# A change to a kernel

A Trainium2 kernel in Tile for eight cores. Each change is traced through the code before it is run; then its result is given, and at the end why.

## The inputs

From the reference program:

~~~python
D_MODEL = 1024
BATCH = 1
SEQ = 512
DEPTH = 1
N_META = 16
BLOCK_Q = 128
DIFF_HEADS = 8
DIFF_HEAD_DIM = 64
DIFF_V_DIM = 2 * DIFF_HEAD_DIM
DIFF_QK = DIFF_HEADS * 2 * DIFF_HEAD_DIM
DIFF_WIDTH = DIFF_HEADS * DIFF_V_DIM
SB_HEADS = 16
SB_HEAD_DIM = 64
SB_WIDTH = SB_HEADS * SB_HEAD_DIM
IN_SIZES = [DIFF_QK, DIFF_QK, DIFF_WIDTH, DIFF_WIDTH,
            SB_WIDTH, SB_WIDTH, SB_WIDTH, SB_WIDTH,
            D_MODEL, D_MODEL]
IN_OFFSETS = [int(v) for v in np.cumsum(IN_SIZES)[:-1]]
N_IN = int(sum(IN_SIZES))
DN_ALPHA = (2.0 * DEPTH) ** 0.25
DN_BETA = (8.0 * DEPTH) ** -0.25
LN_EPS = 1e-5
RMS_EPS = 1e-5
kernel_name = 'hybrid_diffattn_stickbreaking_gated_merge'
_drawn_inputs = setup_float32
def setup_float32(seed: int = 0) -> dict:
    key = jax.random.key(0)
    ks = jax.random.split(key, 14)
    f32 = jnp.float32
    x = jax.random.normal(ks[0], (BATCH, SEQ, D_MODEL), f32)
    meta_tokens = jax.random.normal(ks[1], (N_META, D_MODEL), f32)
    emb_ln_g = 1.0 + 0.02 * jax.random.normal(ks[2], (D_MODEL,), f32)
    emb_ln_b = 0.02 * jax.random.normal(ks[3], (D_MODEL,), f32)
    col_scale = np.concatenate([np.full((n,), DN_BETA if i in (2, 6) else 1.0, np.float32)
                                for i, n in enumerate(IN_SIZES)])
    w_in = jax.random.normal(ks[4], (DEPTH, D_MODEL, N_IN), f32) * (D_MODEL ** -0.5) * jnp.asarray(col_scale)
    b_gate = 0.01 * jax.random.normal(ks[5], (DEPTH, 2, D_MODEL), f32)
    diff_lambda = 0.1 * jax.random.normal(ks[6], (DEPTH, 4, DIFF_HEAD_DIM), f32)
    diff_subln_g = 1.0 + 0.02 * jax.random.normal(ks[7], (DEPTH, DIFF_V_DIM), f32)
    w_br_diff = jax.random.normal(ks[8], (DEPTH, DIFF_WIDTH, D_MODEL), f32) * (DIFF_WIDTH ** -0.5) * DN_BETA
    w_br_sb = jax.random.normal(ks[9], (DEPTH, SB_WIDTH, D_MODEL), f32) * (SB_WIDTH ** -0.5) * DN_BETA
    w_out = jax.random.normal(ks[10], (DEPTH, D_MODEL, D_MODEL), f32) * (D_MODEL ** -0.5) * DN_BETA
    ln_g = 1.0 + 0.02 * jax.random.normal(ks[11], (DEPTH, D_MODEL), f32)
    ln_b = 0.02 * jax.random.normal(ks[12], (DEPTH, D_MODEL), f32)
    return {'x': x, 'meta_tokens': meta_tokens, 'emb_ln_g': emb_ln_g, 'emb_ln_b': emb_ln_b,
            'w_in': w_in, 'b_gate': b_gate, 'diff_lambda': diff_lambda, 'diff_subln_g': diff_subln_g,
            'w_br_diff': w_br_diff, 'w_br_sb': w_br_sb, 'w_out': w_out, 'ln_g': ln_g, 'ln_b': ln_b}
def setup_float32(seed=0):
    import zlib
    import numpy as np
    out = dict(_drawn_inputs(seed))
    spreads = {}
    factors = {'meta_tokens': 4.293,
     'emb_ln_g': 2.765,
     'emb_ln_b': 2.734,
     'b_gate': 34.679,
     'diff_lambda': 5.519,
     'diff_subln_g': 34.807,
     'ln_g': 7.984,
     'ln_b': 8.168}
    for name, (base, spread) in spreads.items():
        noise = np.random.default_rng([zlib.crc32(name.encode()), seed]).standard_normal(out[name].shape)
        drawn = base * np.exp(spread * noise) if base else spread * noise
        out[name] = __import__('jax').numpy.asarray(drawn.astype(out[name].dtype))
    for name, factor in factors.items():
        out[name] = (out[name] * factor).astype(out[name].dtype)
    return out
def setup_inputs():
    return {k: jnp.asarray(v).astype(jnp.bfloat16) for k, v in setup_float32(0).items()}
~~~

## The kernel

This version passes the check below.

~~~python
import numpy as np
import ml_dtypes
from concourse import mybir, bass
from concourse.libnrt import PhysicalAddress
from concourse.replica_groups import get_dma_mask_from_physical, logical_to_physical_core_id
AF = mybir.ActivationFunctionType
ALU = mybir.AluOpType
bf = mybir.dt.bfloat16
f32 = mybir.dt.float32
f32r = mybir.dt.float32r
EPS = 1e-5
ALPHA = 2.0 ** 0.25
NEG = -1e30
GROUPS = [list(range(8))]
Q0 = [max(0, 128 * j - 16) for j in range(5)]
NC = [512 - q for q in Q0]
OFF = [0, 512, 912, 1184, 1328]
def input_shard_spec():
    return {}
def _consts():
    p = np.arange(128)
    ident = np.eye(128, dtype=np.float32)
    negtri = -(p[:, None] >= p[None, :]).astype(np.float32)
    grp = 0.125 * (p[:, None] // 8 == p[None, :] // 8).astype(np.float32)
    blob = np.concatenate([ident, negtri, grp], axis=1).astype(ml_dtypes.bfloat16)
    same = (p[:, None] % 64 == p[None, :] % 64).astype(np.float32)
    fold = (0.5 * same).astype(np.float32)
    slopes = 2.0 ** (-8.0 * np.arange(1, 9) / 8)
    return blob, fold, slopes.astype(np.float32)[:, None]
def gather_route(node, to, frm):
    d = logical_to_physical_core_id(to, node, trn_type="TRN2")
    f = logical_to_physical_core_id(frm, node, trn_type="TRN2")
    return PhysicalAddress.from_phys(d), get_dma_mask_from_physical(f, d)
def kernel(tc, ins, outs):
    nc = tc.nc
    out = outs[0]
    x = ins["x"]
    pid = nc.partition_id()
    blob_h, fold_h, slope_h = _consts()
    blob_d = nc.inline_tensor(blob_h, name="cblob")
    fold_d = nc.inline_tensor(fold_h, name="cfold")
    slope_d = nc.inline_tensor(slope_h, name="cslope")
    import contextlib
    es = contextlib.ExitStack()
    ET = mybir.EngineType
    with es:
        es.enter_context(nc.allow_non_contiguous_dma(reason="column blocks"))
        es.enter_context(nc.allow_low_precision(reason="sums of squares, rounded once"))
        sb = es.enter_context(tc.sbuf_pool(name="sb", bufs=1))
        wk = es.enter_context(tc.sbuf_pool(name="wk", bufs=3))
        w2 = es.enter_context(tc.sbuf_pool(name="w2", bufs=2))
        sm = es.enter_context(tc.sbuf_pool(name="sm", bufs=8))
        pp = es.enter_context(tc.psum_pool(name="pp", bufs=8))
        def pt():
            return pp.tile([128, 512], f32, name="p")
        def ptb():
            return pp.tile([128, 1024], bf, name="p")
        xt = [sb.tile([128, 1024], bf, name=f"x{j}") for j in range(4)]
        x4 = sb.tile([128, 128], bf, name="x4")
        blob = sb.tile([128, 384], bf, name="blob")
        rows = sb.tile([16, 128], bf, name="rows")
        rows2 = sb.tile([3, 128], bf, name="rows2")
        nc.gpsimd.dma_start(out=xt[0][0:16, :], in_=ins["meta_tokens"][:, :])
        nc.sync.dma_start(out=xt[1][:, :], in_=x[0, 112:240, :])
        nc.scalar.dma_start(out=xt[0][16:128, :], in_=x[0, 0:112, :])
        nc.sync.dma_start(out=xt[2][:, :], in_=x[0, 240:368, :])
        nc.scalar.dma_start(out=xt[3][:, :], in_=x[0, 368:496, :])
        nc.sync.dma_start(out=x4[:], in_=x[0, 496:512, :].rearrange("r (k p) -> (r k) p", p=128))
        nc.gpsimd.dma_start(out=blob[:], in_=blob_d[:, :])
        nc.gpsimd.dma_start(out=rows[0:8, :], in_=ins["emb_ln_g"].rearrange("(k p) -> k p", p=128))
        nc.gpsimd.dma_start(out=rows[8:16, :], in_=ins["emb_ln_b"].rearrange("(k p) -> k p", p=128))
        ident = blob[:, 0:128]
        wv_ = ins["w_in"][0].rearrange("(k p) (b c) -> p k b c", p=128, b=10)
        wblk = {}
        def load_w(b):
            t = sb.tile([128, 8, 128], bf, name=f"w{b}")
            nc.sync.dma_start(out=t[:], in_=wv_[:, :, b, bass.ds(pid * 128, 128)])
            wblk[b] = t
        load_w(4)
        load_w(5)
        load_w(0)
        load_w(1)
        wvt = sb.tile([128, 8, 2, 128], bf, name="wvt")
        nc.sync.dma_start(out=wvt[:, :, 1, :], in_=wv_[:, :, 6, bass.ds(pid * 128, 128)])
        nc.sync.dma_start(out=wvt[:, :, 0, :], in_=wv_[:, :, 2, bass.ds(pid * 128, 128)])
        nc.sync.dma_start(out=rows2[0:1, :], in_=ins["diff_subln_g"][:, :])
        nc.sync.dma_start(out=rows2[1:3, :], in_=ins["b_gate"][0, :, bass.ds(pid * 128, 128)])
        Bt = sb.tile([128, 528], f32, name="Bt")
        slope = sb.tile([128, 1], f32, name="slope")
        nc.sync.dma_start(out=slope[:], in_=slope_d[bass.ds(pid, 1), :].to_broadcast([128, 1]))
        load_w(3)
        xr = sb.tile([128, 512], bf, name="xr")
        rowg = {}
        def load_row(nm):
            v = ins[nm] if len(ins[nm].shape) == 1 else ins[nm][0]
            rowg[nm] = sb.tile([128, 512], bf, name="r" + nm)
            nc.sync.dma_start(out=rowg[nm][:], in_=v.rearrange("(h c) -> h c", h=2).unsqueeze(1).to_broadcast([2, 64, 512]))
        for h in range(2):
            nc.sync.dma_start(out=xr[64 * h:64 * h + 64, :], in_=x[0, bass.ds(pid * 64, 64), 512 * h:512 * h + 512])
        lp = sb.tile([128, 4, 64], bf, name="lp")
        nc.sync.dma_start(out=lp[:], in_=ins["diff_lambda"][0:1].to_broadcast([128, 4, 64]))
        load_w(7)
        fold = sb.tile([128, 128], f32, name="fold")
        nc.sync.dma_start(out=fold[:], in_=fold_d[:, :])
        load_row("emb_ln_g")
        load_row("emb_ln_b")
        load_w(8)
        load_row("ln_g")
        load_row("ln_b")
        load_w(9)
        wtail = {}
        for nm in ("w_br_sb", "w_br_diff", "w_out"):
            t = sb.tile([128, 8, 2, 514] if nm == "w_out" else [128, 8, 1024], bf, name="t" + nm)
            wtail[nm] = t
        def load_tail(nm):
            src = ins[nm][0].rearrange("(k p) c -> p k c", p=128)
            for hh in range(2):
                ksl = slice(4 * hh, 4 * hh + 4)
                if nm == "w_out":
                    for h in range(2):
                        nc.sync.dma_start(out=wtail[nm][:, ksl, h, 2:514], in_=src[:, ksl, 512 * h:512 * h + 512])
                else:
                    nc.sync.dma_start(out=wtail[nm][:, ksl, :], in_=src[:, ksl, :])
        load_tail("w_br_sb")
        load_tail("w_br_diff")
        load_tail("w_out")
        hT = sb.tile([128, 8, 528], bf, name="hT")
        mhalf = sb.tile([128, 1], f32, name="mhalf")
        m1 = sb.tile([128, 128], f32, name="m1")
        grp = sb.tile([128, 128], f32, name="grp")
        negtri = sb.tile([128, 128], f32r, name="negtri")
        negones = sb.tile([128, 128], f32r, name="negones")
        def rsqrt_pool(dst, src, n=128, neg=False):
            e = sm.tile([128, 1], f32, name="rsq")
            nc.gpsimd.tensor_scalar(e[:n], src, -1.0 if neg else 1.0, EPS, op0=ALU.mult, op1=ALU.add)
            nc.gpsimd.tensor_tensor(dst, e[:n], mhalf[:n], op=ALU.pow)
        warm = sb.tile([128, 512], bf, name="warm")
        epst = sb.tile([128, 1], f32, name="epst")
        nc.vector.memset(epst[:], EPS)
        nc.vector.memset(warm[:], 0.0)
        wact = sb.tile([128, 1], bf, name="wact")
        oa = [sb.tile([128, 8, 256], bf, name=f"oa{q}") for q in range(2)]
        for q in range(2):
            nc.vector.memset(oa[q][:], 0.0)
        es.enter_context(tc.manual_schedule(engines={ET.DVE, ET.Activation, ET.Pool, ET.PE}))
        if True:
            nc.gpsimd.memset(mhalf[:], -0.5)
            nc.gpsimd.memset(m1[:], -1.0)
            nc.gpsimd.tensor_copy(negones[:], m1[:])
            nc.scalar.activation(wact[:], warm[:, 0:1], AF.Softplus)
            wp = pt()
            mean, rstd = {}, {}
            junk = sb.tile([128, 1024], bf, name="junk")
            def stats_dve(j, between=None):
                st = sm.tile([128, 2, 6], f32, name="st")
                nc.vector.bn_stats(st[:, 0, :], xt[j][:, 0:512])
                nc.vector.bn_stats(st[:, 1, :], xt[j][:, 512:1024])
                if between:
                    between()
                mv = sm.tile([128, 2], f32, name="mv")
                nc.vector.bn_aggr(mv[:], st[:].rearrange("p a b -> p (a b)"))
                mean[j] = mv[:, 0:1]
                rstd[j] = sm.tile([128, 1], f32, name="rs")
                rsqrt_pool(rstd[j][:], mv[:, 1:2])
            asum = {}
            def stats_act(j):
                asum[j] = sm.tile([128, 2], f32, name="as")
                nc.scalar.activation(junk[:], xt[j][:], AF.Identity, scale=1.0 / 1024, accum_out=asum[j][:, 0:1])
                nc.scalar.activation(junk[:], xt[j][:], AF.Square, scale=1.0 / 32, accum_out=asum[j][:, 1:2])
            def stats_fin(j):
                m2 = asum[j]
                nv = sm.tile([128, 1], f32, name="nv")
                nc.vector.scalar_tensor_tensor(nv[:], m2[:, 0:1], m2[:, 0:1], m2[:, 1:2], op0=ALU.mult, op1=ALU.subtract)
                mean[j] = m2[:, 0:1]
                rstd[j] = sm.tile([128, 1], f32, name="rs")
                rsqrt_pool(rstd[j][:], nv[:], neg=True)
            xh = {}
            def apply(j):
                xh[j] = sb.tile([128, 1024], bf, name=f"xh{j}")
                nc.vector.tensor_scalar(xh[j][:], xt[j][:], mean[j], rstd[j][:], op0=ALU.subtract, op1=ALU.mult)
            tp = {}
            GRP = (1, 0, 0, 1)
            BK = [(0, 0), (1, 0), (0, 1), (1, 1), (0, 2), (1, 2), (0, 3), (1, 3)]
            def warmup(n):
                for _ in range(n):
                    nc.tensor.matmul(wp[:], lhsT=warm[:, 0:128], rhs=warm[:], start=True, stop=True)
            def transp(j):
                g = GRP[j]
                if g not in tp:
                    tp[g] = (ptb(), ptb())
                for k in range(8):
                    b, o = BK[k]
                    o = 256 * o + 128 * (j // 2)
                    nc.tensor.transpose(tp[g][b][:, o:o + 128], xh[j][:, 128 * k:128 * k + 128], ident)
            def evac(g, k):
                b, o = BK[k]
                src = tp[g][b][:, 256 * o:256 * o + 256]
                dst = hT[:, k, 0:512].rearrange('p (a c) -> p a c', c=128)[:, 1 - g:3 + g:1 + 2 * g, :]
                src = src.rearrange('p (a c) -> p a c', c=128)
                if b == 1:
                    nc.scalar.activation(dst, src, AF.Identity, bias=cols[:, 8 + k:9 + k], scale=cols[:, k:k + 1])
                else:
                    nc.vector.tensor_scalar(dst, src, cols[:, k:k + 1], cols[:, 8 + k:9 + k], op0=ALU.mult, op1=ALU.add)
            def mm(*a, **k):
                return lambda: nc.tensor.matmul(*a, **k)
            def emit(ops):
                for o in ops:
                    o()
            def mix(long, short):
                n, m, i = len(long), len(short), 0
                for j, o in enumerate(long):
                    o()
                    while i < m and (i + 1) * n <= (j + 1) * m:
                        short[i]()
                        i += 1
                emit(short[i:])
            def proj_ops(w, pieces, dst_ps):
                return [mm(dst_ps[:, d:d + c1 - c0], lhsT=w[:, k, :], rhs=hT[:, k, c0:c1], start=(k == 0), stop=(k == 7))
                        for (c0, c1, d) in pieces for k in range(8)]
            def projT(w, pieces, dst_ps, ks=range(8)):
                for (c0, c1, d) in pieces:
                    for k in ks:
                        nc.tensor.matmul(dst_ps[:, d:d + c1 - c0], lhsT=w[:, k, :], rhs=hT[:, k, c0:c1], start=(k == 0), stop=(k == 7))
            QF, KF, KC = (16, 528, 0), (0, 512, 0), (512, 528, 0)
            QA, QB, KA, KB = [(128, 384, 112)], [(16, 128, 0), (384, 528, 368)], [(128, 384, 128)], [(0, 128, 0), (384, 512, 384)]
            cols = sb.tile([128, 16], f32, name="cols")
            st4 = sm.tile([128, 6], f32, name="st4")
            mv4 = sm.tile([128, 2], f32, name="mv4")
            m4 = sm.tile([128, 2], f32, name="m4")
            nv4 = sm.tile([128, 1], f32, name="nv4")
            rs4 = sm.tile([128, 1], f32, name="rs4")
            xh4 = sb.tile([128, 128], bf, name="xh4")
            t4 = sb.tile([128, 16, 8], f32, name="t4")
            warmup(14)
            stats_act(0)
            stats_dve(1)
            nc.gpsimd.tensor_copy(grp[:], blob[:, 256:384])
            stats_act(3)
            stats_dve(2)
            misc = ptb()
            rowp = misc[:, 0:16]
            nc.tensor.transpose(rowp, rows[:, :], ident[:16, :16])
            apply(1)
            transp(1)
            nc.vector.bn_stats(st4[:], x4[:])
            stats_fin(0)
            nc.vector.tensor_copy(cols[:], rowp)
            nc.vector.bn_aggr(mv4[:], st4[:])
            xh[2] = sb.tile([128, 1024], bf, name="xh2")
            for hf in range(2):
                hs = slice(512 * hf, 512 * hf + 512)
                nc.vector.tensor_scalar(xh[2][:, hs], xt[2][:, hs], mean[2], rstd[2][:], op0=ALU.subtract, op1=ALU.mult)
            nc.vector.scalar_tensor_tensor(mv4[:, 1:2], mv4[:, 0:1], mv4[:, 0:1], mv4[:, 1:2], op0=ALU.mult, op1=ALU.add)
            warmup(1)
            transp(2)
            pk2 = pt()
            ps4 = pk2[:, 64:66]
            nc.tensor.matmul(ps4, lhsT=grp[:], rhs=mv4[:], start=True, stop=True)
            apply(0)
            evac(0, 1)
            evac(0, 0)
            nc.vector.tensor_copy(m4[:], ps4)
            stats_fin(3)
            nc.vector.scalar_tensor_tensor(nv4[:], m4[:, 0:1], m4[:, 0:1], m4[:, 1:2], op0=ALU.mult, op1=ALU.subtract)
            rsqrt_pool(rs4[:], nv4[:], neg=True)
            nc.gpsimd.tensor_copy(negtri[:], blob[:, 128:256])
            transp(0)
            pq, pk = pt(), pt()
            for k in range(2, 8):
                evac(0, k)
            projT(wblk[4], QA, pq)
            apply(3)
            nc.vector.tensor_scalar(xh4[:], x4[:], m4[:, 0:1], rs4[:], op0=ALU.subtract, op1=ALU.mult)
            projT(wblk[5], KA, pk, range(4))
            transp(3)
            tp4 = misc[:, 128:256]
            nc.tensor.transpose(tp4, xh4[:], ident)
            projT(wblk[5], KA, pk, range(4, 8))
            nc.vector.tensor_tensor(t4[:], tp4.rearrange("p (r k) -> p r k", k=8), cols[:, 0:8].unsqueeze(1).to_broadcast([128, 16, 8]), op=ALU.mult)
            evac(1, 1)
            evac(1, 0)
            nc.vector.tensor_tensor(hT[:, :, 512:528].rearrange("p k r -> p r k"), t4[:], cols[:, 8:16].unsqueeze(1).to_broadcast([128, 16, 8]), op=ALU.add)
            pqd = pt()
            projT(wblk[0], QA, pqd)
            for k in range(2, 8):
                evac(1, k)
            projT(wblk[5], KB, pk)
            projT(wblk[5], [KC], pk2)
            projT(wblk[4], QB, pq)
            projT(wblk[0], QB, pqd)
        qd = sb.tile([128, 512], f32r, name="qd")
        kd = sb.tile([128, 528], f32r, name="kd")
        qs = sb.tile([128, 512], f32r, name="qs")
        ks = sb.tile([128, 640], f32r, name="ks")
        nc.gpsimd.tensor_scalar(ks[:, 528:640], m1[:, 0:112], 0.0, None, op0=ALU.mult)
        nc.gpsimd.iota(Bt[:], pattern=[[1, 528]], base=0, channel_multiplier=0, allow_small_or_imprecise_dtypes=True)
        nc.scalar.activation(Bt[:], Bt[:], AF.Copy, scale=slope[:])
        nc.vector.tensor_copy(ks[:, 0:512], pk[:])
        nc.scalar.activation(qs[:], pq[:], AF.Copy, scale=0.125)
        nc.vector.tensor_copy(ks[:, 512:528], pk2[:, 0:16])
        nc.gpsimd.affine_select(out=Bt[:, 384:528], in_=Bt[:, 384:528], pattern=[[-1, 144]],
                                compare_op=ALU.is_ge, fill=NEG, base=16, channel_multiplier=1)
        identr = sb.tile([128, 128], f32r, name="identr")
        nc.gpsimd.tensor_copy(identr[:], ident)
        nc.vector.tensor_scalar(qd[:], pqd[:], 0.125, None, op0=ALU.mult)
        zt = [[None, None] for _ in range(3)]
        def zcols(j, h, c0=0, c1=None):
            c1 = NC[j] if c1 is None else c1
            base = OFF[j] - OFF[2] if j >= 2 else 0
            return zt[min(j, 2)][h][:, base + c0:base + c1]
        spt = sb.tile([128, 2, 1344], f32r, name="spt")
        aT = sb.tile([128, 2, 1344], bf, name="aT")
        G = {3: spt[:, :, OFF[4]:OFF[4] + 16]}
        for j in (0, 1, 2):
            G[j] = sb.tile([128, 2, NC[j + 1]], f32r, name=f"G{j}")
        def causal(t, j):
            n = min(128, NC[j])
            v = t[:, :, OFF[j]:OFF[j] + n]
            nc.gpsimd.affine_select(out=v, in_=v, pattern=[[0, 2], [1, n]], compare_op=ALU.is_ge, fill=0.0,
                                    base=15 if j == 0 else -1, channel_multiplier=-1)
        def sums(j):
            if j in (1, 2, 3):
                src = spt[:, :, OFF[j]:OFF[j] + NC[j]]
                nc.vector.tensor_copy(G[j - 1][:, :, 0:128], src[:, :, 0:128])
                nc.vector.tensor_tensor(G[j - 1][:, :, 128:NC[j]], src[:, :, 128:NC[j]], G[j][:, :, :], op=ALU.add)
        SO, SN, JS = [0, 512, 912], [512, 400, 432], [(0,), (1,), (4, 3, 2)]
        for i in (2, 1, 0):
            zt[i] = [pt(), pt()]
            for j in JS[i]:
                for h in range(2):
                    hs = slice(64 * h, 64 * h + 64)
                    nc.tensor.matmul(zcols(j, h), lhsT=ks[hs, 128 * j:128 * j + 128], rhs=qs[hs, Q0[j]:512],
                                     start=(j in (0, 1, 4)), stop=False, skip_group_check=True)
            for h in range(2):
                nc.scalar.activation(spt[:, h, SO[i]:SO[i] + SN[i]], zt[i][h][:, 0:SN[i]], AF.Softplus)
            for j in JS[i]:
                causal(spt, j)
                sums(j)
        def prefix_ops(i):
            ops = []
            for j in JS[i]:
                for h in range(2):
                    ops.append(mm(zcols(j, h), lhsT=negtri[:], rhs=spt[:, h, OFF[j]:OFF[j] + NC[j]],
                                  start=False, stop=(j == 4), skip_group_check=True))
            for j in JS[i]:
                if j < 4:
                    for h in range(2):
                        ops.append(mm(zcols(j, h, 128 if j else 112), lhsT=negones[:], rhs=G[j][:, h, :],
                                      start=False, stop=True, skip_group_check=True))
            return ops
        def prefix(i, ops=None):
            emit(prefix_ops(i) if ops is None else ops)
            for h in range(2):
                nc.scalar.activation(aT[:, h, SO[i]:SO[i] + SN[i]], zt[i][h][:, 0:SN[i]], AF.Exp)
            for j in JS[i]:
                causal(aT, j)
        vt = sb.tile([128, 5, 256], bf, name="vt")
        vd, vs = vt[:, :, 0:128], vt[:, :, 128:256]
        def values(j, eng, short=()):
            p = pt()
            mix([mm(p[:, 0:256], lhsT=hT[:, k, 128 * j:128 * j + 128], rhs=wvt[:, k, :, :].rearrange("p a b -> p (a b)"),
                    start=(k == 0), stop=(k == 7)) for k in range(8)], list(short))
            if eng is nc.scalar:
                nc.scalar.copy(vt[:, j, :], p[:, 0:256])
            else:
                nc.vector.tensor_copy(vt[:, j, :], p[:, 0:256])
        def values_last(p):
            return p, [mm(p[:, 16 * a_:16 * a_ + 16], lhsT=wvt[:, k, a_, :], rhs=hT[:, k, 512:528], start=(k == 0), stop=(k == 7))
                       for a_ in range(2) for k in range(8)]
        def values_last1(p):
            v4 = sb.tile([128, 32], bf, name="v4")
            nc.vector.tensor_copy(v4[:], p[:, 0:32])
            return v4
        def values_last2(v4):
            p = ptb()
            for a_ in range(2):
                nc.tensor.transpose(p[:16, 128 * a_:128 * a_ + 128], v4[:, 16 * a_:16 * a_ + 16], ident)
            nc.tensor.transpose(p[:, 256:259], rows2[:, :], ident[:3, :3])
            nc.vector.tensor_copy(vt[:16, 4, :], p[:16, 0:256])
            nc.vector.tensor_scalar(sg4[:], p[:, 256:257], 0.4, None, op0=ALU.mult)
            nc.vector.tensor_scalar(hb[:], p[:, 257:259], 0.5, None, op0=ALU.mult)
        ex = {nm: sb.tile([128, 8, 66 if nm == "md" else 64], bf, name="x" + nm) for nm in ("ys", "md", "ms", "yd")}
        cc = es.enter_context(tc.collective(replica_groups=GROUPS, shared_outs=[t[:] for t in ex.values()] + [t[:] for t in oa], sems=8))
        sem = dict(zip(list(ex) + [(0, 0), (0, 1), (1, 0), (1, 1)], cc.sems))
        inc = {}
        def send(nm, src):
            inc[nm] = cc.remote_dma_broadcast_einops(ex[nm][:], src[:].rearrange("p (s f) -> p s f", s=8), remote_sem=sem[nm], rearrange="R p S f -> S p R f")
        def recv(nm):
            cc.wait_inc(sem[nm], inc[nm], acquire=[ex[nm][:]])
        def fold_stats(src):
            st = sm.tile([128, 6], f32, name="fst")
            nc.vector.bn_stats(st[:], src)
            mv = sm.tile([128, 2], f32, name="fmv")
            nc.vector.bn_aggr(mv[:], st[:])
            nc.vector.scalar_tensor_tensor(mv[:, 1:2], mv[:, 0:1], mv[:, 0:1], mv[:, 1:2], op0=ALU.mult, op1=ALU.add)
            return mv
        def fold_mm(mv):
            ps = pt()
            return ps, [mm(ps[:, 0:2], lhsT=fold[:], rhs=mv[:], start=True, stop=True)]
        def fold_rows(ps):
            md = sm.tile([128, 2], f32, name="fmd")
            nc.vector.tensor_copy(md[:], ps[:, 0:2])
            nv = sm.tile([128, 1], f32, name="fvv")
            nc.vector.scalar_tensor_tensor(nv[:], md[:, 0:1], md[:, 0:1], md[:, 1:2], op0=ALU.mult, op1=ALU.subtract)
            rs = sm.tile([128, 1], f32, name="frs")
            rsqrt_pool(rs[:], nv[:], neg=True)
            return md, rs
        Ex, nmx, Px, ssx, rcx, ATx, yx, rrx = ({} for _ in range(8))
        def S_mm(i):
            L = 144 + 128 * i
            qsl = slice(128 * i, 128 * i + 128)
            lo = max(0, L - 512)
            S0 = [pt(), pt()] if lo else None
            S = [pt(), pt()]
            ops = []
            if lo:
                for c in range(2):
                    ops.append(mm(S0[c][:, 0:16], lhsT=qd[64 * c:64 * c + 64, qsl], rhs=kd[64 * c:64 * c + 64, 0:lo], start=True, stop=True))
            for c in range(2):
                ops.append(mm(S[c][:, 0:L - lo], lhsT=qd[64 * c:64 * c + 64, qsl], rhs=kd[64 * c:64 * c + 64, lo:L], start=True, stop=True))
            return L, lo, S0, S, ops
        def S_max(i, L, lo, S0, S, ops=None):
            for c in range(2):
                E = Ex[i, c] = w2.tile([128, 528], f32, name=f"E{c}")
                nm = nmx[i, c] = sm.tile([128, 1], f32, name="nm")
                init = 3.0e38
                if lo:
                    nm0 = sm.tile([128, 1], f32, name="nm0")
                    nc.vector.tensor_tensor_reduce(out=E[:, 0:lo], in0=S0[c][:, 0:16], in1=Bt[:, 528 - L:528 - L + lo], scale=-1.0, scalar=init,
                                                   op0=ALU.add, op1=ALU.min, accum_out=nm0[:])
                    init = nm0[:]
                nc.vector.tensor_tensor_reduce(out=E[:, lo:L], in0=S[c][:, 0:L - lo], in1=Bt[:, 528 - L + lo:528], scale=-1.0, scalar=init,
                                               op0=ALU.add, op1=ALU.min, accum_out=nm[:])
        def S_exp(i):
            L = 144 + 128 * i
            for c in range(2):
                Px[i, c] = wk.tile([128, 528], bf, name=f"P{c}")
                ssx[i, c] = sm.tile([128, 1], f32, name="ss")
                nc.scalar.activation(Px[i, c][:, 0:L], Ex[i, c][:, 0:L], AF.Exp, bias=nmx[i, c][:], scale=-1.0, accum_out=ssx[i, c][:])
        def dg(i):
            L = 144 + 128 * i
            r0 = rcx[i] = sm.tile([128, 2], f32, name="r0")
            t = sm.tile([128, 1], f32, name="tt")
            nc.vector.reciprocal(r0[:, 1:2], ssx[i, 1][:])
            nc.vector.reciprocal(r0[:, 0:1], ssx[i, 0][:])
            nc.vector.scalar_tensor_tensor(t[:], r0[:, 1:2], ssx[i, 0][:], nlam[:], op0=ALU.mult, op1=ALU.mult)
            nc.vector.scalar_tensor_tensor(Px[i, 0][:, 0:L], Px[i, 1][:, 0:L], t[:], Px[i, 0][:, 0:L], op0=ALU.mult, op1=ALU.add)
            nc.vector.tensor_scalar(r0[:, 1:2], r0[:, 0:1], 128.0 ** -0.5, None, op0=ALU.mult)
        def C(i):
            nt = i + 2
            ATx[i] = AT = w2.tile([128, 640], bf, name="AT")
            at = pt()
            yx[i] = y = pt()
            for j in range(nt):
                n = 128 if j < nt - 1 else 16
                o = at[:n, 128 * j:128 * j + 128] if j < nt - 1 else y[:n, 128:256]
                nc.tensor.matmul(o, lhsT=Px[i, 0][:, 128 * j:128 * j + n], rhs=ident, start=True, stop=True)
            w = 128 * (nt - 1)
            if i in (3, 1):
                nc.scalar.copy(AT[:, 0:w], at[:, 0:w])
                nc.vector.tensor_copy(AT[:16, w:w + 128], y[:16, 128:256])
            else:
                nc.vector.tensor_copy(AT[:, 0:w], at[:, 0:w])
                nc.scalar.copy(AT[:16, w:w + 128], y[:16, 128:256])
        def AV_ops(i):
            nt = i + 2
            ns = [128] * (nt - 1) + [16]
            return [mm(yx[i][:, 0:128], lhsT=ATx[i][:n, 128 * j:128 * j + 128], rhs=vd[:n, j, :], start=(j == 0), stop=(j == nt - 1))
                    for j, n in enumerate(ns)]
        def AV(i, ops=None):
            emit(AV_ops(i) if ops is None else ops)
            y = yx[i]
            jk = w2.tile([128, 128], bf, name="jk")
            ssq = sm.tile([128, 1], f32, name="ssq")
            nc.scalar.activation(jk[:], y[:, 0:128], AF.Square, scale=rcx[i][:, 1:2], accum_out=ssq[:])
            rrx[i] = sm.tile([128, 1], f32, name="rr")
            rsqrt_pool(rrx[i][:], ssq[:])
        YdT = sb.tile([128, 512], bf, name="YdT")
        def yn_(i):
            rrx[i, "yn"] = yn = wk.tile([128, 128], bf, name="yn")
            nc.vector.tensor_scalar(yn[:], yx[i][:, 0:128], rcx[i][:, 0:1], rrx[i][:], op0=ALU.mult, op1=ALU.mult)
        def T(i):
            qsl = slice(128 * i, 128 * i + 128)
            yt = ptb()
            nc.tensor.transpose(yt[:, 0:128], rrx[i, "yn"][:], ident)
            nc.vector.scalar_tensor_tensor(YdT[:, qsl], yt[:, 0:128], sg4[:], g2d[:, qsl], op0=ALU.mult, op1=ALU.mult)
        def tanh_of(b, short=()):
            p = pt()
            mix(proj_ops(wblk[b], [QF], p), list(short))
            return p, gate_act(p)
        sgm = {}
        def gate_act(p, bias=None):
            th = w2.tile([128, 512], f32, name="th")
            nc.scalar.activation(th[:], p[:], AF.Tanh, bias=0.0 if bias is None else bias, scale=0.5)
            return th
        wsum = sb.tile([128, 1], f32, name="wsum")
        def m_send(g, nm, extra=None):
            t_, th = g
            w = 66 if extra is not None else 64
            sgm[nm] = sg = sb.tile([128, 8, w], bf, name=f"sg{t_}")
            nc.vector.tensor_scalar(sg[:, :, 0:64], th[:].rearrange("p (s f) -> p s f", s=8), 0.5, 0.5, op0=ALU.mult, op1=ALU.add)
            if extra is not None:
                m = extra[:].unsqueeze(2).to_broadcast([128, 8, 1])
                nc.vector.tensor_copy(sg[:, :, 64:65], m)
                nc.vector.tensor_tensor(sg[:, :, 65:66], m, sg[:, :, 64:65], op=ALU.subtract)
            sg = sg[:].rearrange("p s f -> p (s f)")
            send(nm, sg)
        lpp = sb.tile([128, 2, 64], f32, name="lpp")
        lps = sb.tile([128, 2], f32, name="lps")
        sg4 = sb.tile([128, 1], f32, name="sg4")
        hb = sb.tile([128, 2], f32, name="hb")
        lpe = sb.tile([128, 2], f32, name="lpe")
        nlam = sb.tile([128, 1], f32, name="nlam")
        hr = w2.tile([128, 512], f32, name="th")
        hrr = sb.tile([128, 514], f32r, name="hrr")
        hsum = sm.tile([128, 1], f32, name="hsum")
        pk = pt()
        kops = proj_ops(wblk[1], [KF], pk)
        p2 = prefix_ops(2)
        emit(kops[:3])
        mix(kops[3:], p2[:8])
        nc.vector.tensor_copy(kd[:, 0:512], pk[:])
        pk2 = pt()
        projT(wblk[1], [KC], pk2)
        nc.vector.tensor_copy(kd[:, 512:528], pk2[:, 0:16])
        prefix(2, p2[8:])
        mvr = fold_stats(xr[:])
        nc.vector.tensor_tensor(lpp[:, 0, :], lp[:, 0, :], lp[:, 1, :], op=ALU.mult)
        nc.vector.tensor_tensor(lpp[:, 1, :], lp[:, 2, :], lp[:, 3, :], op=ALU.mult)
        nc.vector.reduce_sum(lps[:], lpp[:], axis=mybir.AxisListType.X)
        prefix(1)
        prefix(0)
        foldr = sb.tile([128, 128], f32r, name="foldr")
        nc.gpsimd.tensor_copy(foldr[:], fold[:])
        sso = [sb.tile([128, 2], f32r, name=f"sso{q}") for q in range(2)]
        for t_ in sso:
            nc.gpsimd.tensor_copy(t_[:], m1[:, 0:2])
        s2 = S_mm(2)
        emit(s2[4])
        S_max(2, *s2)
        nc.scalar.activation(lpe[:], lps[:], AF.Exp)
        S_exp(2)
        psr, fops = fold_mm(mvr)
        vp4, vops = values_last(psr[:, 64:96])
        values(0, nc.scalar, fops + vops)
        md, rs = fold_rows(psr)
        nc.vector.scalar_tensor_tensor(hr[:], xr[:], md[:, 0:1], rowg["emb_ln_g"][:], op0=ALU.subtract, op1=ALU.mult)
        v4 = values_last1(vp4)
        nc.vector.tensor_tensor(nlam[:], lpe[:, 1:2], lpe[:, 0:1], op=ALU.subtract)
        nc.vector.tensor_scalar(nlam[:], nlam[:], -0.2, None, op0=ALU.add)
        nc.vector.scalar_tensor_tensor(hr[:], hr[:], rs[:], rowg["emb_ln_b"][:], op0=ALU.mult, op1=ALU.add)
        dg(2)
        s3 = S_mm(3)
        o3 = s3[4]
        values(1, nc.scalar, [lambda: emit(o3[0:2]), lambda: emit(o3[2:4])])
        S_max(3, *s3)
        S_exp(3)
        s1 = S_mm(1)
        emit(s1[4])
        S_max(1, *s1)
        S_exp(1)
        dg(3)
        values(2, nc.scalar)
        values_last2(v4)
        values(3, nc.vector)
        pgd, thd = tanh_of(3)
        C(2)
        C(3)
        nc.scalar.activation(hrr[:, 2:514], hr[:], AF.Copy, scale=ALPHA, accum_out=hsum[:])
        s0 = S_mm(0)
        emit(s0[4])
        S_max(0, *s0)
        S_exp(0)
        dg(1)
        g2d = sb.tile([128, 512], bf, name="g2d")
        nc.vector.scalar_tensor_tensor(g2d[:], thd[:], 1.0, pgd[:], op0=ALU.add, op1=ALU.mult)
        yp = pt()
        for j in range(5):
            n = 128 if j < 4 else 16
            for h in range(2):
                nc.tensor.matmul(yp[64 * h:64 * h + 64, Q0[j]:512], lhsT=vs[:n, j, 64 * h:64 * h + 64],
                                 rhs=aT[:n, h, OFF[j]:OFF[j] + NC[j]], start=(j == 0), stop=(j == 4), skip_group_check=True)
        dg(0)
        AV(2)
        AV(3)
        yn_(2)
        yn_(3)
        phs = pt()
        pgs, ths = tanh_of(7, short=[mm(phs[:, 0:1], lhsT=fold[:], rhs=hsum[:], start=True, stop=True)])
        T(2)
        T(3)
        C(1)
        C(0)
        g2s = sb.tile([128, 512], bf, name="g2s")
        nc.vector.tensor_scalar(hrr[:, 0:1], phs[:, 0:1], 1.0 / 512, None, op0=ALU.mult)
        nc.vector.scalar_tensor_tensor(hrr[:, 1:2], phs[:, 0:1], 1.0 / 512, hrr[:, 0:1], op0=ALU.mult, op1=ALU.subtract)
        nc.vector.scalar_tensor_tensor(g2s[:], ths[:], 1.0, pgs[:], op0=ALU.add, op1=ALU.mult)
        YsT = sb.tile([128, 512], bf, name="YsT")
        nc.vector.scalar_tensor_tensor(YsT[:], yp[:], 0.5, g2s[:], op0=ALU.mult, op1=ALU.mult)
        send("ys", YsT)
        pmd = pt()
        ops = proj_ops(wblk[8], [QF], pmd)
        emit(ops[:2])
        AV(1)
        emit(ops[2:4])
        AV(0)
        emit(ops[4:])
        yn_(1)
        yn_(0)
        gmd = (0, gate_act(pmd, hb[:, 0:1]))
        CW = [(0, 194), (194, 514)]
        po = [pt() for _ in CW]
        pre = [mm(po[q][:, 0:c1 - c0], lhsT=identr[:], rhs=hrr[:, c0:c1], start=True, stop=False, skip_group_check=True)
               for q, (c0, c1) in enumerate(CW)]
        pms = pt()
        ops = proj_ops(wblk[9], [QF], pms)
        emit(ops[:2])
        pre[0]()
        emit(ops[2:4])
        T(1)
        emit(ops[4:6])
        T(0)
        emit(ops[6:7])
        pre[1]()
        emit(ops[7:])
        send("yd", YdT)
        nc.scalar.activation(junk[:].rearrange("p (o a b) -> p o a b", o=1, a=2), wtail["w_out"][:, bass.ds(pid, 1), :, 2:514],
                             AF.Copy, scale=1.0 / 1024, accum_out=wsum[:])
        m_send(gmd, "md", wsum)
        gms = (1, gate_act(pms, hb[:, 1:2]))
        nc.scalar.activation(wact[:], epst[:], AF.Abs_reciprocal_sqrt)
        m_send(gms, "ms")
        def branch(w, YA, half):
            p = pt()
            for cb in range(4):
                for R in range(8):
                    nc.tensor.matmul(p[:, 64 * cb:64 * cb + 64], lhsT=w[:, R, 512 * half + 128 * cb:512 * half + 128 * cb + 128], rhs=YA[:, R, :],
                                     start=(R == 0), stop=(R == 7))
            return p[:, 0:256]
        recv("ys")
        recv("md")
        recv("ms")
        ms = sb.tile([128, 2, 256], bf, name="ms")
        def branch_s(half):
            p = branch(wtail["w_br_sb"], ex["ys"], half)
            nc.vector.tensor_tensor(ms[:, half, :], p, ex["ms"][:, 4 * half:4 * half + 4, :].rearrange("p a b -> p (a b)"), op=ALU.mult)
        branch_s(0)
        branch_s(1)
        recv("yd")
        for h in range(2):
            nc.vector.tensor_copy(wtail["w_out"][:, :, h, 0:2], ex["md"][:, :, 64:66])
        mg = sb.tile([128, 8, 64], bf, name="mg")
        mdm = sb.tile([128, 2, 256], bf, name="mdm")
        for half in range(2):
            p = branch(wtail["w_br_diff"], ex["yd"], half)
            nc.vector.tensor_tensor(mdm[:, half, :].rearrange("p (a b) -> p a b", a=4), p.rearrange("p (a b) -> p a b", a=4),
                                    ex["md"][:, 4 * half:4 * half + 4, 0:64], op=ALU.mult)
            nc.vector.tensor_tensor(mg[:, 4 * half:4 * half + 4, :].rearrange("p a b -> p (a b)"), mdm[:, half, :], ms[:, half, :], op=ALU.add)
        nmo = sm.tile([128, 1], f32, name="nmo")
        rso = sm.tile([128, 1], f32, name="rso")
        zg = w2.tile([128, 512], f32, name="th")
        ob = [sb.tile([128, 256], bf, name=f"ob{q}") for q in range(2)]
        pso = pt()
        dat = [po[0][:, 2:194], po[1][:, 0:320]]
        cs = [slice(0, 192), slice(192, 512)]
        for ks_ in (range(4), range(4, 8)):
            for q, (c0, c1) in enumerate(CW):
                for k in ks_:
                    for h in range(2):
                        nc.tensor.matmul(po[q][64 * h:64 * h + 64, 0:c1 - c0], lhsT=mg[:, k, :], rhs=wtail["w_out"][:, k, h, c0:c1],
                                         start=False, stop=(k == 7), skip_group_check=True)
                if ks_[-1] == 7:
                    if q == 0:
                        nc.vector.tensor_scalar(nmo[:], po[0][:, 0:1], po[0][:, 1:2], -1.0, op0=ALU.add, op1=ALU.mult)
                    nc.scalar.activation(junk[:, cs[q]], dat[q], AF.Square, bias=nmo[:], accum_out=sso[q][:, 0:1])
        for q in range(2):
            nc.vector.scalar_tensor_tensor(zg[:, cs[q]], dat[q], nmo[:], rowg["ln_g"][:, cs[q]], op0=ALU.add, op1=ALU.mult)
            nc.tensor.matmul(pso[:, 0:2], lhsT=foldr[:], rhs=sso[q][:], start=(q == 0), stop=(q == 1))
        nc.scalar.activation(rso[:], pso[:, 0:1], AF.Abs_reciprocal_sqrt, bias=epst[:], scale=1.0 / 512)
        for q in range(2):
            c = slice(256 * q, 256 * q + 256)
            nc.vector.scalar_tensor_tensor(ob[q][:], zg[:, c], rso[:], rowg["ln_b"][:, c], op0=ALU.mult, op1=ALU.add)
        for q in range(2):
            nc.sync.dma_start(out=out[0, 0:64].rearrange("r (h q c) -> q h r c", h=2, q=2)[q], in_=ob[q][:])
        for arm in tc.SwitchCoreId([ET.Pool], n=512):
            r = arm.logical % 8
            dst, mask = gather_route(arm.node_id_4, arm.logical - r, arm.logical)
            n = sum(bin(gather_route(arm.node_id_4, arm.logical - r, arm.logical - r + q)[1]).count("1") for q in range(1, 8))
            for q in range(2):
                for h in range(2):
                    if r == 0:
                        cc.wait_inc(sem[q, h], n, acquire=[oa[q][64 * h:64 * h + 64]])
                    else:
                        hs = slice(64 * h, 64 * h + 64)
                        cc.remote_dma(oa[q][hs, r, :], ob[q][hs, :], remote_sem=sem[q, h], pid=dst.pnc, routing_id=dst.rid, dma_engine_mask=mask)
        ov = out[0].rearrange("(R r) (h q c) -> h q r R c", r=64, h=2, q=2)
        for q in range(2):
            for h in range(2):
                (nc.sync if h == 0 else nc.scalar).dma_start(out=ov[h, q][:, 1:8, :], in_=oa[q][64 * h:64 * h + 64, 1:8, :])
~~~

## The check

Each version is built for the chip and then run in the instruction-level simulator with its race detector on. The run must end, and the outputs must be finite and agree with the reference within bounds. A version can fail by a data race, a semaphore race, a deadlock, NaN or inf, wrong values, a read of memory that it has not written, or a refusal by the build. The simulator fills memory that was never written with NaN and refuses most reads of bytes that still belong to an earlier tile. Tile gives a tile its slot at its first write; tiles of one tag take their slots in the order in which the code first writes them, while other ready work may be reordered; a deadlock over slots is found when the kernel is built. The race detector takes semaphore waits and drains, with what follows from them, as order. Queue order serves between TensorE's matmuls and transposes, except in the row-tile case below; on another engine it does not order a compute instruction's write after an earlier compute instruction's read, whatever the distance. It also counts as data races, when nothing orders them, two engines on one PSUM bank and 32-partition quadrant, reads included; two matmuls from different row tiles of one tiling mode into one bank and quadrant; and two Pool instructions in which different Q7 cores both read or both write the same 16 partitions, the cores being counted from each operand's start partition. A wait on an engine's compute instruction covers its earlier compute instructions. Most reads of SBUF or PSUM bytes last written under another tensor's name are refused, padding included.

## Change 1, to the kernel above

~~~diff
--- before.py
+++ after.py
@@ -544,11 +544,11 @@
         vp4, vops = values_last(psr[:, 64:96])
         values(0, nc.scalar, fops + vops)
         md, rs = fold_rows(psr)
-        nc.vector.scalar_tensor_tensor(hr[:], xr[:], md[:, 0:1], rowg["emb_ln_g"][:], op0=ALU.subtract, op1=ALU.mult)
+        nc.gpsimd.scalar_tensor_tensor(hr[:], xr[:], md[:, 0:1], rowg["emb_ln_g"][:], op0=ALU.subtract, op1=ALU.mult)
         v4 = values_last1(vp4)
         nc.vector.tensor_tensor(nlam[:], lpe[:, 1:2], lpe[:, 0:1], op=ALU.subtract)
         nc.vector.tensor_scalar(nlam[:], nlam[:], -0.2, None, op0=ALU.add)
-        nc.vector.scalar_tensor_tensor(hr[:], hr[:], rs[:], rowg["emb_ln_b"][:], op0=ALU.mult, op1=ALU.add)
+        nc.gpsimd.scalar_tensor_tensor(hr[:], hr[:], rs[:], rowg["emb_ln_b"][:], op0=ALU.mult, op1=ALU.add)
         dg(2)
         s3 = S_mm(3)
         o3 = s3[4]
~~~

### Trace

1. Hunk by hunk:
- Line 1: the first write of `hr` (`xr - md[:, 0:1]`, times `rowg["emb_ln_g"]`) goes from `nc.vector` to `nc.gpsimd`. Buffers: `hr` [128,512] f32 in pool `w2`, tag "th", bufs=2; `xr` and `rowg` bf16 [128,512]; `md` f32 [128,2].
- Line 2: the in-place update (`hr * rs + rowg["emb_ln_b"]`) makes the same move. Buffers: `hr`, `rs` f32 [128,1], `rowg` bf16. No shape, index, PSUM tile or explicit semaphore changes.

2. Is any operand of line 1 in PSUM, which GpSimd cannot access? `fold_rows` has `md = sm.tile([128, 2], f32, name="fmd")` and `nc.vector.tensor_copy(md[:], ps[:, 0:2])`. The PSUM read stays on VectorE and `md` is an SBUF copy. `xr`, `rowg` and `hr` come from `sb` and `w2`, both made by `tc.sbuf_pool`. The memory question closes on these declarations.

3. Is any operand of line 2 in PSUM? `rs = sm.tile([128, 1], f32, name="frs")` is SBUF, written by `rsqrt_pool(rs[:], nv[:], neg=True)`. `hr` and `rowg["emb_ln_b"]` are SBUF. Closed.

4. Is the instruction itself legal on Pool? The operands are two SBUF tensors, one [128,1] f32 scalar and an f32 output, with subtract/mult and mult/add. The printed kernel's compute instructions on Pool are memset, tensor_copy, tensor_scalar, tensor_tensor, iota and affine_select; none is a scalar_tensor_tensor. The Trainium skill, in its VectorE page, describes a compiler check on `scalar_tensor_tensor` for differing SBUF start partitions; all starts here are partition 0. It does not say whether the Pool form exists. No printed line refuses it and none proves it, so a residual build risk remains open.

5. Can the second Pool instruction see stale `hr`? The Trainium skill's GPSIMD page warns that consecutive Pool instructions are not a barrier between Q7 cores when one core reads another's partitions. Both instructions start at partition 0 and cover 128, so core k writes and reads 16k to 16k+15 each time. `hr` is also a Tile tile with tracked RAW and WAW dependencies, and `manual_schedule` fixes order while the dependency tracking remains Tile's. The in-place read and write name identical f32 elements: element n is read for result n. No overlap at another offset exists.

6. Does the second instruction read `rs` before it exists? `rsqrt_pool` writes `e[:n]` and then `dst` on Pool, and these precede both new instructions in code. `rs` starts at partition 0 as well. The dependency on `dst` is tracked through the tile, and `md` and `nv` come from VectorE ahead of it. Closed.

7. Does the reader of `hr` still wait? `nc.scalar.activation(hrr[:, 2:514], hr[:], AF.Copy, scale=ALPHA, accum_out=hsum[:])` on ScalarE now depends on Pool instead of VectorE. The access to `hr` names the same tile, so the semaphore follows its last writer. No other line reads `hr`.

8. Can tag "th" (two slots) deadlock? First writes in code order are `hr`, `th` of `tanh_of(3)`, `th` of `tanh_of(7)`, the two gate `th` tiles, and `zg`. `hr` takes one slot and the first `th` the other. The third waits for the release of `hr`, whose last reader is the `hrr` activation. That activation precedes `tanh_of(7)` in code on the same engine, ScalarE. The order is unaltered by the move.

9. Can Pool's in-order queue close a cycle? Ahead of the new instructions stand the `causal(aT, j)` selects, the `foldr` and `sso` copies, and `rsqrt_pool` for `rs`. Their producers are earlier ScalarE, VectorE and Pool work or initial loads. The new instructions wait on `md`, `rs` and the early sync loads of `xr` and `rowg`. Next on Pool is `rsqrt_pool(rrx[i][:], ssq[:])` in `AV(2)`. Nothing before `hrr` on ScalarE needs it: `S_exp(3)`, `S_exp(1)` and the copies in `C(2)`, `C(3)` use VectorE and TensorE results. No cycle forms.

10. Do VectorE neighbours lose an order? `values_last1`, the two `nlam` operations and `dg(2)` touch `v4`, `nlam`, `Px` and `rcx`, none of them `hr`. The port sharing with GpSimd costs time only.

11. Do values shift? The formula, scalars and f32 destination are identical, so any rounding difference stays at f32 level before `hrr`. Closed.

12. Weighing: the riskiest new access is the in-place Pool update of `hr`, closed by matching partitions and tile tracking. The only surviving doubt is a build refusal of the instruction on Pool, which no printed line establishes. The forecast is a pass.

Verdict before the run: it passes the check (chance of passing: 64 in 100).

### Result

The version was refused by the build.

~~~text
ValueError: I-617: Engine Pool is invalid for TensorScalarPtr instruction. Must be DVE. A scalar_tensor_tensor runs only on the Vector engine (DVE), and the compiler refuses the program. Use nc.vector.scalar_tensor_tensor
~~~

## Trying a fix

The message says that a `scalar_tensor_tensor`, built as TensorScalarPtr, runs only on DVE, and that the program put one on Pool. The change set this off twice: both `hr` lines became `nc.gpsimd.scalar_tensor_tensor`. Step 4 named the form as an open build risk without deciding it. The build stopped at the first refusal, and the message names no line, so both calls need mending; no other printed line issues this form on Pool. A repair must keep the `hr` arithmetic on Pool with a form allowed there. Each fused call is two elementwise operations, so four `tensor_tensor` calls do it, an instruction that `rsqrt_pool` already issues on Pool. `md[:, 0:1]` and `rs[:]` are broadcast along the free dimension, which avoids a pointer-scalar operand. Returning to `nc.vector` would undo the change.

~~~diff
--- before.py
+++ after.py
@@ -545,9 +545,11 @@
         values(0, nc.scalar, fops + vops)
         md, rs = fold_rows(psr)
-        nc.gpsimd.scalar_tensor_tensor(hr[:], xr[:], md[:, 0:1], rowg["emb_ln_g"][:], op0=ALU.subtract, op1=ALU.mult)
+        nc.gpsimd.tensor_tensor(hr[:], xr[:], md[:, 0:1].to_broadcast([128, 512]), op=ALU.subtract)
+        nc.gpsimd.tensor_tensor(hr[:], hr[:], rowg["emb_ln_g"][:], op=ALU.mult)
         v4 = values_last1(vp4)
         nc.vector.tensor_tensor(nlam[:], lpe[:, 1:2], lpe[:, 0:1], op=ALU.subtract)
         nc.vector.tensor_scalar(nlam[:], nlam[:], -0.2, None, op0=ALU.add)
-        nc.gpsimd.scalar_tensor_tensor(hr[:], hr[:], rs[:], rowg["emb_ln_b"][:], op0=ALU.mult, op1=ALU.add)
+        nc.gpsimd.tensor_tensor(hr[:], hr[:], rs[:].to_broadcast([128, 512]), op=ALU.mult)
+        nc.gpsimd.tensor_tensor(hr[:], hr[:], rowg["emb_ln_b"][:], op=ALU.add)
         dg(2)
         s3 = S_mm(3)
~~~

No `scalar_tensor_tensor` is left on Pool. The four calls compute the same f32 formula, start at partition 0, and stay in SBUF, and Tile tracks each in-place step on `hr`. No tile is added, so tag `th` and the space total stay as they were. The new risks are a refusal of the zero-step broadcast or of mixed bf16 and f32 inputs on Pool. Both are small, and the order of the Pool queue closes no cycle. Chance of passing: 87 in 100.

The patched version passed the check.

The run shows that, with the refused form gone, the check reports no further fault, and that Pool `tensor_tensor` calls with a broadcast f32 operand and a bf16 one build and give values within bounds; the version was not run on a chip. The patch cures the fault and keeps all of the `hr` arithmetic on Pool. It gives up the fused form: four Pool instructions stand for two. The two replacements were tested only together.

## Why change 1 failed

A `scalar_tensor_tensor` may be issued on the Vector engine only. The rule comes from the build's message. Either moved line alone would break it; operands, memory and order play no part. Before the change both calls stood on `nc.vector`, which is what protected them.

On a chip. The build refuses this version, so no program exists and nothing reaches a chip.

The trace in hindsight. Step 4 observed rightly that among the kernel's Pool instructions "none is a scalar_tensor_tensor" and kept "a residual build risk", but step 12 still forecast a pass because "no printed line establishes" a refusal. The slip lay in that weighing: an instruction kind new to its engine was treated as probably legal.

The printed code gave a hint, not a proof: every `scalar_tensor_tensor` before the change is on `nc.vector`, and `rsqrt_pool` on Pool uses separate `tensor_scalar` and `tensor_tensor` calls. Only someone who knew the builder's rule could be certain.

Step 9 gives too short a list of ScalarE work ahead of the `hrr` activation: it omits the `values` copies and `gate_act` in `tanh_of(3)`. These do not read `rrx` either, so its conclusion about a cycle stands. Step 7's "No other line reads `hr`" is false: the second moved line reads `hr` in place, as step 5 itself says; the wait of the `hrr` activation is not affected. On order, memory and values the refusal says nothing. The patched version's pass agrees with the conclusions there, though for its own four instructions and not for the refused ones.

To carry over. When a change moves an instruction to another engine, check that this engine accepts that instruction kind, apart from whether its operands are legal there. A `scalar_tensor_tensor` must stay on the Vector engine; on Pool, separate `tensor_tensor` calls with the per-partition operand broadcast passed here.
